# A change to a kernel

A Trainium2 kernel in raw Bass. Each change is traced through the code before it is run; then its result is given, and at the end why.

## The inputs

From the reference program:

~~~python
D_MODEL = 1024
BATCH = 1
SEQ = 512
DEPTH = 1
CHUNK = 64
N_META = 16
SB_HEADS = 4
SB_HEAD_DIM = 64
SB_WIDTH = SB_HEADS * SB_HEAD_DIM
SSM_WIDTH = D_MODEL // 2
SSM_GROUP = 16
SSM_GROUPS = SSM_WIDTH // SSM_GROUP
SSM_STATE = 64
FFN_DIM = ((8 * D_MODEL // 3 + 127) // 128) * 128
CONV_WIDTH = 3
Q_BLOCK = 128
N_BRANCH = 2
IN_WIDTH = 3 * SB_WIDTH + SSM_WIDTH + N_BRANCH * D_MODEL
RMS_EPS = 1e-6
DT_MIN = 1e-3
DT_MAX = 1e-1
A_RE_MAX = -1e-4
kernel_name = "hybrid_stickbreak_s5_convffn"
_drawn_inputs = setup_inputs
def setup_inputs(seed: int = 0) -> dict:
    key = jax.random.key(seed)
    ks = jax.random.split(key, 24)
    f32 = jnp.float32
    nrm = lambda k, shape, s: (jax.random.normal(k, shape, f32) * s).astype(f32)
    n_idx = jnp.arange(SSM_STATE, dtype=f32)
    log_step = jax.random.uniform(ks[8], (DEPTH, SSM_GROUPS), f32,
                                  math.log(DT_MIN), math.log(DT_MAX))
    return {
        "x": nrm(ks[0], (BATCH, SEQ, D_MODEL), 1.0),
        "meta_tokens": nrm(ks[1], (N_META, D_MODEL), 1.0),
        "norm1_g": 1.0 + nrm(ks[2], (DEPTH, D_MODEL), 0.01),
        "w_in": nrm(ks[3], (DEPTH, D_MODEL, IN_WIDTH), D_MODEL ** -0.5),
        "q_norm_g": 1.0 + nrm(ks[4], (DEPTH, SB_HEAD_DIM), 0.01),
        "k_norm_g": 1.0 + nrm(ks[5], (DEPTH, SB_HEAD_DIM), 0.01),
        "ssm_a_re": -0.5 * (1.0 + nrm(ks[6], (DEPTH, SSM_GROUPS, SSM_STATE), 0.01)),
        "ssm_a_im": math.pi * n_idx + nrm(ks[7], (DEPTH, SSM_GROUPS, SSM_STATE), 0.01),
        "ssm_log_step": log_step,
        "ssm_b_re": nrm(ks[9], (DEPTH, SSM_GROUPS, SSM_STATE, SSM_GROUP), (2 * SSM_GROUP) ** -0.5),
        "ssm_b_im": nrm(ks[10], (DEPTH, SSM_GROUPS, SSM_STATE, SSM_GROUP), (2 * SSM_GROUP) ** -0.5),
        "ssm_c_re": nrm(ks[11], (DEPTH, SSM_GROUPS, SSM_GROUP, SSM_STATE), (2 * SSM_STATE) ** -0.5),
        "ssm_c_im": nrm(ks[12], (DEPTH, SSM_GROUPS, SSM_GROUP, SSM_STATE), (2 * SSM_STATE) ** -0.5),
        "ssm_d": nrm(ks[13], (DEPTH, SSM_GROUPS, SSM_GROUP), 1.0),
        "w_glu": nrm(ks[14], (DEPTH, SSM_WIDTH, SSM_WIDTH), SSM_WIDTH ** -0.5),
        "b_glu": nrm(ks[15], (DEPTH, SSM_WIDTH), 0.01),
        "w_attn_proj": nrm(ks[16], (DEPTH, SB_WIDTH, D_MODEL), SB_WIDTH ** -0.5),
        "w_ssm_proj": nrm(ks[17], (DEPTH, SSM_WIDTH, D_MODEL), SSM_WIDTH ** -0.5),
        "w_o": nrm(ks[18], (DEPTH, D_MODEL, D_MODEL), D_MODEL ** -0.5),
        "norm2_g": 1.0 + nrm(ks[19], (DEPTH, D_MODEL), 0.01),
        "w_up": nrm(ks[20], (DEPTH, D_MODEL, 2 * FFN_DIM), D_MODEL ** -0.5),
        "conv_w": nrm(ks[21], (DEPTH, CONV_WIDTH, 2 * FFN_DIM), CONV_WIDTH ** -0.5),
        "conv_b": nrm(ks[22], (DEPTH, 2 * FFN_DIM), 0.01),
        "w_down": nrm(ks[23], (DEPTH, FFN_DIM, D_MODEL), FFN_DIM ** -0.5),
    }
def setup_inputs(seed=0):
    import zlib
    import numpy as np
    out = dict(_drawn_inputs(seed))
    spreads = {}
    factors = {'norm1_g': 8.0,
     'q_norm_g': 8.0,
     'k_norm_g': 8.0,
     'ssm_a_re': 64.0,
     'ssm_a_im': 40.408,
     'ssm_log_step': 40.328,
     'ssm_b_re': 57.776,
     'ssm_b_im': 57.92,
     'ssm_c_re': 57.32,
     'ssm_c_im': 57.576,
     'b_glu': 58.151,
     'norm2_g': 31.598,
     'conv_b': 32.596}
    for name, (base, spread) in spreads.items():
        noise = np.random.default_rng([zlib.crc32(name.encode()), seed]).standard_normal(out[name].shape)
        drawn = base * np.exp(spread * noise) if base else spread * noise
        out[name] = __import__('jax').numpy.asarray(drawn.astype(out[name].dtype))
    for name, factor in factors.items():
        out[name] = (out[name] * factor).astype(out[name].dtype)
    return out
~~~

## The kernel

This version passes the check below. Parts that the changes do not touch are left out, as marked.

~~~python
from contextlib import ExitStack
import concourse.bass as bass
from concourse import mybir
F32 = mybir.dt.float32
F32R = mybir.dt.float32r
BF16 = mybir.dt.bfloat16
ALU = mybir.AluOpType
ACT = mybir.ActivationFunctionType
P = 128
D = 1024
SEQ = 512
META = 16
L = META + SEQ
LATE0 = 12
LL = L - LATE0
HL, HLL = L // 2, LL // 2
KD = D // P
# ... lines 18 to 20 left out
GROUPS, GH, ST = 32, 16, 64
KS = SW // P
PAIRS = GROUPS // 2
# ... lines 24 to 31 stand in the diff
ROUNDS = 4
UT = 11
# ... lines 34 to 44 left out
Q_LAST = 512
(S_STEP, S_MAG, S_SIN, S_SINH, S_COS, S_TH, S_LST, S_LRE, S_N, S_FR, S_FI, S_D2, S_D4, S_DEN, S_NR,
 S_T1, S_T2) = range(17)
U_SSM, U_K, U_V, U_Q, U_GATE, U_GLU, U_PROJ, U_WO, U_UP, U_DOWN, U_END = \
    0, 4, 6, 8, 10, 26, 28, 36, 44, 88, 104
KEY0 = (0, 128, 256, 384, 400)
REGIONS = ((0, 0, 0, 12, 256), (0, 244, 1, 128, 256),
# ... lines 52 to 58 left out
Q_SPLIT = 256
# ... lines 60 to 86 left out
def hybrid_trunk(nc, x, meta_tokens, norm1_g, w_in, q_norm_g, k_norm_g, ssm_a_re, ssm_a_im,
                 ssm_log_step, ssm_b_re, ssm_b_im, ssm_c_re, ssm_c_im, ssm_d, w_glu, b_glu,
                 w_attn_proj, w_ssm_proj, w_o, norm2_g, w_up, conv_w, conv_b, w_down, out):
    u_dram = nc.dram_tensor("u_dram", (SW, T8, NC), F32, kind="Internal").ap()
    y_dram = nc.dram_tensor("y_dram", (SW, T8, NC), F32, kind="Internal").ap()
    ctx = ExitStack()
    with ctx:
        def alloc(stack, name, shape, dt=F32):
            return stack.enter_context(nc.sbuf_tensor(name, shape, dt))
        def sb(name, shape, dt=F32):
            return alloc(ctx, name, shape, dt)
        def sem(name):
            return ctx.enter_context(nc.semaphore(name))
        ps = ctx.enter_context(nc.psum_tensor("ps", [P, 8, 512], F32))
        raw = [sb(f"raw{i}", [P, UT * P]) for i in range(2)]
        hi = [sb(f"hi{i}", [P, UT * P], F32R) for i in range(2)]
        lo = [sb(f"lo{i}", [P, UT * P], F32R) for i in range(2)]
        xh = sb("xh", [P, KD, L], F32R)
        xl = sb("xl", [P, KD, L], F32R)
        hT = sb("hT", [P, KD, L])
        ident = sb("ident", [P, P])
# ... lines 108 to 115 stand in the diff
        start.close()
        mix = ExitStack()
        gates = alloc(mix, "gates", [P, 16 * LL])
        ta, tb, sq0, sq1 = (gates[:, 16 * LL - (i + 1) * L:16 * LL - i * L] for i in range(4))
        sq = [sq0, sq1]
        hout_end = 16 * LL - 4 * L
        HOUT = 2 * RP * (T8 + 1) * GH
        vT = [gates[:, i * L:(i + 1) * L] for i in range(2)]
        gate = [gates[:, i * LL:(i + 1) * LL] for i in range(16)]
# ... lines 125 to 130 stand in the diff
        pad = alloc(mix, "pad", [P, 4 * (L - LL)])
        vh = alloc(mix, "vh", [P, 5, SBW], F32R)
# ... lines 133 to 141 left out
        g1 = alloc(mix, "g1", [P, KD])
# ... lines 143 to 162 left out
        colc = alloc(early, "colc", [P, P])
        sm = alloc(early, "sm", [P, 17, PAIRS])
# ... lines 165 to 205 left out
        yo = [alloc(fin, f"yo{i}", [P, SEQ]) for i in range(2)]
# ... lines 207 to 211 left out
        unit_done = sem("unit_done")
        drained = sem("drained")
# ... lines 214 to 220 stand in the diff
        stack_full = sem("stack_full")
        cols_t = sem("cols_t")
        g1_set = sem("g1_set")
        cols_set = sem("cols_set")
        xt_ps = sem("xt_ps")
# ... lines 226 to 236 stand in the diff
        ct_set = sem("ct_set")
        pw_set = sem("pw_set")
# ... lines 239 to 317 left out
        dve_link = sem("dve_link")
        pool_link = sem("pool_link")
        def psum2(bank, width, part=slice(0, P)):
# ... lines 321 to 326 stand in the diff
                count[0] += 1
                ins.then_inc(link, 1)
# ... lines 329 to 347 left out
        def move_taps(eng, r):
# ... lines 349 to 351 left out
            eng.wait_ge(masks_set, 3)
# ... lines 353 to 358 left out
        def _(sp):
            def in_cols(c0):
                return w_in[0].rearrange("(k p) c -> p k c", p=P)[:, :, c0:c0 + P]
            def load(slot, parts):
                at = 0
                for src in parts:
                    n = src.shape[1] * src.shape[2]
                    sp.dma_start(raw[slot][:, at:at + n].rearrange("p (k c) -> p k c", c=src.shape[2]),
                                 src).then_inc(raw_in[slot], 16)
# ... lines 368 to 371 left out
            def source(unit):
# ... lines 373 to 382 left out
                if unit < U_PROJ:
                    c0 = 2 * P * (unit - U_GLU)
                    return halved(w_glu[0].rearrange("(k p) c -> p k c", p=P)[:, :, c0:c0 + 2 * P])
                if unit < U_WO:
                    c0 = P * (unit - U_PROJ)
                    return [w[0].rearrange("(k p) c -> p k c", p=P)[:, :, c0:c0 + P]
                            for w in (w_attn_proj, w_ssm_proj)]
                c0 = P * (unit - U_WO)
                return halved(w_o[0].rearrange("(k p) c -> p k c", p=P)[:, :, c0:c0 + P])
            def up_source(f, part):
                src = w_up[0].rearrange("(k p) c -> p k c", p=P)
                return halved(src[:, :, bass.ds(f * P + part * FFN, P)])
# ... lines 395 to 407 stand in the diff
                    .then_inc(bc_in, 16)
                for d in range(2):
                    sp.dma_start(cdup[:, c, :, d, :],
                                 c_in[0].rearrange("(t g) h p -> (g h) t p", g=8)).then_inc(bc_in, 16)
            rows = [(stack[:, 1, :], conv_w[0].rearrange("j (m c) -> (j m) c", c=P)[0:P, :]),
# ... lines 413 to 418 left out
            for dst, src in rows:
                sp.dma_start(dst, src).then_inc(par_in, 16)
            def u_write(r):
                sp.wait_ge(drained, r + 1)
                sp.dma_start(u_dram[r * P:(r + 1) * P], uy[:, r % 2]).then_inc(u_out[r], 16)
            def u_read(r):
                sp.wait_ge(u_out[r], 16)
                if r >= 2:
                    sp.wait_ge(y_ps, r - 1)
                src = u_dram[r * P:(r + 1) * P].rearrange("(g h) j c -> j h g c", h=GH)
                for j in range(T8):
                    p0 = GH * (T8 - 1 - j)
                    sp.dma_start(uc[p0:p0 + GH, r % 2], src[j]).then_inc(u_in[r], 16)
            def toep_move(r):
                move_taps(sp, r)
            def y_write(r):
                sp.wait_ge(yg_set, r + 1)
                dst = y_dram[r * P:(r + 1) * P].rearrange("(g h) j c -> j h g c", h=GH)
                for j in range(T8):
                    sp.dma_start(dst[j], yg[GH * j:GH * (j + 1)]).then_inc(y_out[r], 16)
            def y_read(_):
                for r in range(ROUNDS):
                    sp.wait_ge(y_out[r], 16 * T8)
                sp.wait_ge(st_set, ROUNDS)
                sp.wait_ge(y_ps, ROUNDS)
                sp.dma_start(yT[:], y_dram.rearrange("(r p) j c -> p r j c", p=P)).then_inc(y_in, 16)
            move = {"u_write": u_write, "u_read": u_read, "toep": toep_move, "y_write": y_write,
                    "y_read": y_read}
            for done in range(U_UP - 2):
                sp.wait_ge(lo_ready, done + 1)
# ... lines 449 to 451 left out
            with sp.Fori(0, KF) as f:
                for part in range(2):
                    sp.wait_ge(lo_ready, f * 2 + (U_UP - 1 + part))
                    load(part, up_source(f, part))
            def store(m, s):
                sp.wait_ge(yt_set, m + 1)
                dst = out[0].rearrange("(t p) c -> p t c", p=P)[:, :, bass.ds(m * P, P)]
                sp.dma_start(dst, yt[s][:]).then_inc(out_done[s], 16)
            def down_load(m):
                for half in range(2):
                    sp.wait_ge(lo_ready, m * 2 + (U_DOWN - 1 + half))
# ... lines 463 to 471 left out
            for s in range(2):
                sp.wait_ge(out_done[s], 16 * KD // 2)
        @block.gpsimd
        def _(pool):
            link = linker(pool, pool_link)
            pool.memset(stack[:, 0, :], 0.0).then_inc(stack_zero, 1)
            link(pool.memset(ident[:], 0.0))
            link(pool.affine_select(out=ident[:], in_=ident[:], compare_op=ALU.not_equal, fill=1.0,
                                    base=0, pattern=[[-1, P]], channel_multiplier=1))
            pool.memset(ones[:], 1.0).then_inc(masks_set, 1)
            pool.wait_ge(masks_set, 1)
            link(pool.memset(rot[:, 0, :, 0:1], 1.0))
            link(pool.memset(rot[:, 1, :, 0:1], 0.0))
# ... lines 485 to 489 left out
            pool.memset(pw[:, 1, 0, :], 0.0).then_inc(masks_set, 1)
            pool.wait_ge(masks_set, 2)
            link(pool.memset(toep[:], 0.0))
# ... lines 493 to 503 stand in the diff
                    n *= s
# ... lines 505 to 517 left out
            pool.wait_ge(small_v, 3)
# ... lines 519 to 534 left out
            def output_map(r):
# ... lines 536 to 546 left out
                link(pool.tensor_tensor(o[0], o[0], t, ALU.add))
                link(pool.tensor_tensor(o[1], a[0], b[1], ALU.mult))
                link(pool.tensor_tensor(t, a[1], b[0], ALU.mult))
                link(pool.tensor_tensor(o[1], o[1], t, ALU.subtract))
                pool.nop().then_inc(h_ready, 1)
            for j in range(6):
                square(j + 1, j)
            pool.wait_ge(pw_set, 1)
# ... lines 555 to 560 stand in the diff
            pool.nop().then_inc(rot_set, 1)
            pool.wait_ge(rot_set, 1)
# ... lines 563 to 574 left out
            first = Q_LAST - KEY0[4]
# ... lines 576 to 579 left out
            pool.affine_select(out=mask_last[:], in_=mask_last[:], compare_op=ALU.is_gt,
                               fill=NEG, base=first, pattern=[[1, META]],
                               channel_multiplier=-1).then_inc(masks_set, 1)
            pool.wait_ge(masks_set, 4)
# ... lines 584 to 599 left out
            for m in range(KD):
# ... lines 601 to 603 left out
                else:
                    pool.wait_ge(h_acc, m)
                    pool.tensor_tensor(acc[:], acc[:], sqh[m % 2][:], ALU.add).then_inc(h_acc, 1)
            def product(f, s):
                pool.wait_ge(silu_a, f + 1)
                pool.wait_ge(cv_v, f * 2 + 2)
                pool.tensor_tensor(cv[s][:, 1], cv[s][:, 0], cv[s][:, 1], ALU.mult)\
                    .then_inc(act_p, 1)
# ... lines 612 to 615 left out
        def _(act):
            link = linker(act, act_link)
            def split(unit, slot, n):
                act.wait_ge(raw_in[slot], (unit - slot) * 16 + 32)
                if not isinstance(unit, int) or unit >= 2:
                    act.wait_ge(unit_done, unit - 1)
                act.activation(hi[slot][:, 0:n * P], raw[slot][:, 0:n * P], ACT.Copy)\
                    .then_inc(hi_ready, 1)
# ... lines 624 to 632 left out
                .then_inc(stk_in, 16)
            act.preload_act_table_set("natural_log_exp_and_others")
# ... lines 635 to 661 stand in the diff
                act.wait_ge(drained, unit + 1)
                if i >= 2:
                    act.wait_ge(normed, i - 1)
                act.activation(sq[i % 2][:, 0:w], (kT if is_k else qT)[:, t, 0:w], ACT.Square)\
                    .then_inc(sq_ready, 1)
            def norm(i):
                is_k, t, _ = norm_of(i)
                w = L if is_k else LL
                act.wait_ge(ss_v, i + 1)
                link(act.activation(ta[:, 0:w], tb[:, 0:w], ACT.Ln))
                act.activation(ta[:, 0:w], ta[:, 0:w], ACT.Exp, scale=-0.5).then_inc(rs_a, 1)
            def prep(r):
# ... lines 674 to 677 left out
            def turn_v(t):
                act.wait_ge(v_t, t + 1)
                c0 = P * t
                act.activation(vh[:, 0:4, c0:c0 + P],
                               ps[:, 4, :].rearrange("p (k c) -> p k c", c=P), ACT.Copy)
                act.activation(vh[:, 4, c0:c0 + P], ps[:, 5, 0:P], ACT.Copy).then_inc(vh_set, 1)
            def readout(r):
# ... lines 685 to 696 left out
            def head_k(t):
# ... lines 698 to 700 left out
                act.activation(kh[:], kT[:, t], ACT.Copy).then_inc(kh_set, 1)
# ... lines 702 to 707 left out
            def scores(h):
                for two in (BANKS[0:2], BANKS[2:4]):
# ... lines 710 to 714 left out
                    for b in two:
                        o = bank_cols(b)
                        act.activation(aw[:, o], aw[:, o], ACT.Ln, bias=1.0).then_inc(z_ln, 1)
# ... lines 718 to 739 left out
            def values(h):
                act.wait_ge(av_ps, h + 1)
                part = slice(DH * (h % 2), DH * (h % 2) + DH)
                act.activation(atth[part, h // 2, 0:Q_SPLIT - LATE0],
                               ps[part, 4, 0:Q_SPLIT - LATE0], ACT.Copy)
                act.activation(atth[part, h // 2, Q_SPLIT - LATE0:LL], ps[part, 5, 0:L - Q_SPLIT],
                               ACT.Copy).then_inc(ath_set, 1)
            def gelu(i):
                if i == 0:
                    act.wait_ge(y_in, 16)
                for r in (2 * i, 2 * i + 1):
# ... lines 751 to 757 stand in the diff
                if unit >= U_GLU:
                    act.wait_ge(unit_done, unit + 1)
                    for mm in range(2):
# ... lines 761 to 763 left out
                        act.activation(halves(gt[mm][:], HL), psum2(2 * mm, HL), ACT.Sigmoid,
# ... lines 765 to 767 left out
                    for mm in range(2):
                        m = 2 * (unit - U_GLU) + mm
                        act.wait_ge(glu_val, m + 1)
                        act.activation(sh[:, m], gt[mm][:], ACT.Copy).then_inc(sh_set, 1)
# ... lines 772 to 788 left out
            def mixed_hi(m):
                act.wait_ge(m_sum, m + 1)
                act.activation(mh[:, m], ma[m % 2][:], ACT.Copy).then_inc(mh_set, 1)
# ... lines 792 to 801 left out
            for m in range(KD):
# ... lines 803 to 806 left out
                act.activation(xh[:, m, 0:LL], hT[:, m, LATE0:L], ACT.Copy,
                               scale=cols[:, COL_N2 + m:COL_N2 + m + 1]).then_inc(zh_set, 1)
                if m >= 2:
                    act.wait_ge(h_acc, m - 1)
                act.activation(sqh[m % 2][:], hT[:, m, LATE0:L], ACT.Square).then_inc(h_sq, 1)
# ... lines 812 to 816 left out
            act.activation(rb[:, 0:LL], rb[:, 0:LL], ACT.Exp, scale=-0.5).then_inc(r2_a, 1)
            act.preload_act_table_set("silu_and_others")
            def cast_product(f, s):
                act.wait_ge(act_p, f + 1)
                act.activation(ah[:, bass.ds(f, 1), :].rearrange("p a c -> p (a c)"), cv[s][:, 1],
                               ACT.Copy).then_inc(ah_set, 1)
            def up(f, s, tiles=KD):
                for part in range(2):
# ... lines 825 to 830 left out
                    act.activation(cv[s][:, part], ut[s][:, part, 2:2 + SEQ], ACT.Identity,
                                   bias=cols[:, bass.ds(m + COL_CB, 1)],
                                   scale=cols[:, bass.ds(m + COL_CW, 1)]).then_inc(cv_a, 1)
# ... lines 834 to 846 left out
            def turned(m, s, stored):
# ... lines 848 to 850 left out
                act.activation(yt[s][:], ps[:, 4 + s, :].rearrange("p (t c) -> p t c", c=P),
                               ACT.Copy).then_inc(yt_set, 1)
# ... lines 853 to 866 left out
        def _(dve):
            link = linker(dve, dve_link)
            def split(unit, slot, n):
                dve.wait_ge(hi_ready, unit + 1)
                dve.tensor_tensor(lo[slot][:, 0:n * P], raw[slot][:, 0:n * P],
                                  hi[slot][:, 0:n * P].bitcast(F32), ALU.subtract)\
                   .then_inc(lo_ready, 1)
            def newton(r, v, t, factor=1.0):
                link(dve.tensor_tensor(t, r, r, ALU.mult))
                link(dve.tensor_tensor(t, t, v, ALU.mult))
                link(dve.tensor_scalar(t, t, -0.5 * factor, 1.5 * factor, ALU.mult, ALU.add))
                return dve.tensor_tensor(r, r, t, ALU.mult)
            dve.wait_ge(stk_in, 16 * STK_DMAS)
            sr = slice(ROW_STEP, ROW_STEP + PAIRS)
            dve.tensor_copy(stack[sr, 0, :].rearrange("r (g p) -> r g p", g=2),
                            lst[sr].unsqueeze(2).broadcast_to([PAIRS, 2, ST]))\
               .then_inc(stack_full, 1)
# ... lines 884 to 902 stand in the diff
                link(dve.tensor_tensor(s(o), s(a), s(b), op))
            are = colc[:, ROW_ARE:ROW_ARE + PAIRS]
            aim = colc[:, ROW_AIM:ROW_AIM + PAIRS]
            dve.tensor_scalar(s(S_LRE), are, A_RE_MAX, None, ALU.min).then_inc(small_v, 1)
            dve.wait_ge(small_v, 1)
            dve.wait_ge(small_a, 1)
            link(dve.tensor_tensor(s(S_LST), s(S_LRE), s(S_STEP), ALU.mult))
            link(dve.tensor_tensor(s(S_TH), aim, s(S_STEP), ALU.mult))
            link(dve.tensor_scalar(s(S_N), s(S_TH), 1.0 / TWO_PI, ROUND_MAGIC, ALU.mult, ALU.add))
            link(dve.tensor_scalar(s(S_N), s(S_N), ROUND_MAGIC, None, ALU.subtract))
            for c in (CW1, CW2, CW3):
# ... lines 914 to 928 stand in the diff
            link(dve.reciprocal(s(S_DEN), s(S_DEN)))
            link(dve.tensor_tensor(skip_i[:], ident[0:GH, 0:GH].unsqueeze(1)
                                   .broadcast_to([GH, GROUPS, GH]),
                                   colc[0:GH, ROW_SKIP:ROW_SKIP + GROUPS].unsqueeze(2)
                                   .broadcast_to([GH, GROUPS, GH]), ALU.mult))
            def small(_):
                dve.wait_ge(small_a, 2)
                tt(S_T1, S_SINH, S_SINH, ALU.mult)
                link(dve.tensor_scalar(s(S_COS), s(S_T1), -2.0, 1.0, ALU.mult, ALU.add))
                dve.wait_ge(masks_set, 2)
# ... lines 939 to 951 left out
                dve.tensor_tensor(s(S_D2), s(S_D4), s(S_D4), ALU.mult).then_inc(small_v, 1)
                dve.wait_ge(small_v, 3)
# ... lines 954 to 972 left out
            def turns(_):
# ... lines 974 to 976 left out
                    extend_turns(dve, link, j, t)
                link(dve.tensor_copy(decay[:, :, 1:NC], sm[:, S_D2, :].unsqueeze(2)
# ... lines 979 to 988 stand in the diff
                if i:
                    dve.tensor_copy(cols[:], ps[:, 6, 0:NCOLS]).then_inc(cols_set, 1)
                    dve.wait_ge(cols_set, 1)
                    return
                for c in range(2):
                    src = ps[:, 4 + c, :].rearrange("p (r g h) -> p r g h", g=2, h=GH)
                    for g in range(2):
                        part = slice(ST * g, ST * g + ST)
                        ins = dve.tensor_scalar(ct[part, c], src[part, :, g, :], 1.0 - 2.0 * c,
                                                None, ALU.mult)
                ins.then_inc(ct_set, 1)
            def norm(i):
                is_k, tile, _ = norm_of(i)
# ... lines 1002 to 1005 left out
                dve.tensor_scalar(halves(tb[:, 0:2 * w], w), psum2(4, w), 1.0 / DH, EPS, ALU.mult,
                                  ALU.add).then_inc(ss_v, 1)
# ... lines 1008 to 1012 left out
            def prep(r):
# ... lines 1014 to 1024 left out
            def state(r):
# ... lines 1026 to 1058 left out
                forward(1, ALU.add).then_inc(st_set, 1)
            def turn_v(t):
# ... lines 1061 to 1064 left out
                dve.tensor_tensor(vl[:, 4, c], ps[:, 5, 0:P], vh[:, 4, c].bitcast(F32),
                                  ALU.subtract).then_inc(vl_set, 1)
            def readout(r):
# ... lines 1068 to 1081 left out
            def scores(h):
# ... lines 1083 to 1090 left out
                for two in (BANKS[0:2], BANKS[2:4]):
# ... lines 1092 to 1097 left out
                    for b in two:
                        o = bank_cols(b)
                        dve.scalar_tensor_tensor(aw[:, o], aw[:, o], 2.0,
                                                 ps[:, 4 + b, 0:BANK_COLS[b]],
                                                 ALU.mult, ALU.subtract).then_inc(z_abs, 1)
                for n, b in enumerate(BANKS):
                    dve.wait_ge(z_ln, AB * h + n + 1)
                    o = bank_cols(b)
                    dve.scalar_tensor_tensor(aw[:, o], ps[:, 4 + b, 0:BANK_COLS[b]], 0.0,
                                             aw[:, o], ALU.max, ALU.add).then_inc(soft_set, 1)
# ... lines 1108 to 1173 left out
            steps = {"spread": spread, "columns": columns, "small": small, "powers": powers,
# ... lines 1175 to 1198 left out
            for m in range(KD):
# ... lines 1200 to 1211 left out
                dve.tensor_tensor(halves(mb[m % 2][:], HLL), psum2(b + 2, HLL),
                                  halves(gate[KD + m], HLL), ALU.mult).then_inc(m_gated, 1)
# ... lines 1214 to 1221 left out
            for m in range(KD):
                unit = U_WO + m
                dve.wait_ge(unit_done, unit + 1)
                dve.tensor_tensor(halves(hT[:, m, LATE0:L], HLL), psum2(4 + 2 * (m % 2), HLL),
                                  halves(hT[:, m, LATE0:L], HLL), ALU.add).then_inc(h_set, 1)
# ... lines 1227 to 1237 left out
            newton(rb[:, 0:LL], nv[:], sqh[0][:]).then_inc(r2_set, 1)
            dve.wait_ge(r2_set, 1)
            def product_lo(f, s_):
                dve.wait_ge(ah_set, f + 1)
                at = bass.ds(f, 1)
                dve.tensor_tensor(al[:, at, :].rearrange("p a c -> p (a c)"), cv[s_][:, 1],
                                  ah[:, at, :].bitcast(F32).rearrange("p a c -> p (a c)"),
                                  ALU.subtract).then_inc(al_set, 1)
            def up(f, s_, tiles=KD):
                for part in range(2):
# ... lines 1248 to 1250 left out
                    dve.tensor_tensor(halves(ut[s_][:, part], HLL), psum2(4 * s_ + 2 * part, HLL),
                                      halves(rb[:, 0:LL], HLL), ALU.mult).then_inc(up_v, 1)
# ... lines 1253 to 1274 left out
            def down(m, s_):
# ... lines 1276 to 1281 left out
                dve.tensor_tensor(yo[s_][:], ps[:, s_, :],
                                  hT[:, bass.ds(m, 1), META:L].rearrange("p a c -> p (a c)"),
                                  ALU.add).then_inc(y_add, 1)
# ... lines 1285 to 1292 left out
        def _(pe):
            def three(outs, weights, acts, start, stop):
                for i, (w, a) in enumerate(((0, 0), (0, 1), (1, 0))):
                    for c, o in enumerate(outs):
                        ins = pe.matmul(o, weights[w], acts(a, c), start=start and i == 0,
                                        stop=stop and i == 2)
                return ins
# ... lines 1300 to 1310 stand in the diff
                                                     col0 + (c + 1) * width],
                                k == 0, k == count - 1)
                return ins
            pe.wait_ge(masks_set, 1)
            pe.wait_ge(stack_full, 1)
            pe.wait_ge(stk_in, 16 * STK_DMAS)
# ... lines 1317 to 1339 stand in the diff
                if i:
                    pe.wait_ge(par_in, 16 * PAR_DMAS)
                    pe.transpose(ps[:, 6, 0:P], stack[:, 1, :], ident[:])
                    n2 = NCOLS - P
                    pe.transpose(ps[:, 6, P:P + n2], stack[0:n2, 2, :], ident[0:n2, 0:n2])\
# ... lines 1345 to 1352 left out
            def norm(i):
# ... lines 1354 to 1360 left out
            def prep(r):
# ... lines 1362 to 1386 left out
            def readout(r):
# ... lines 1388 to 1397 left out
            def turn_v(t):
                pe.wait_ge(drained, U_V + t + 1)
                for kb in range(5):
# ... lines 1401 to 1408 stand in the diff
                for bank in BANKS:
                    if bank == 0:
                        ins.then_inc(z_part, 1)
                        for s_, n in used45:
                            pe.wait_ge(s_, n)
                    mine = [g for g in REGIONS if g[0] == bank]
                    for n, (_, c0, kb, q0, q1) in enumerate(mine):
                        for i, (kk, qq) in enumerate(((kh, qzh), (kh, qzl), (kl, qzh))):
                            ins = pe.matmul(ps[:, 4 + bank, c0:c0 + q1 - q0],
# ... lines 1418 to 1450 left out
            def values(h):
# ... lines 1452 to 1455 left out
                for low, bank, origin in ((True, 4, LATE0), (False, 5, Q_SPLIT)):
                    mine = [g for g in REGIONS if (g[4] == Q_SPLIT) == low]
# ... lines 1458 to 1466 left out
            steps = {"spread": spread, "columns": columns,
                     "norm": norm, "prep": prep, "state": state, "readout": readout,
                     "scores": scores, "suffix": suffix, "values": values, "turn_v": turn_v}
            def run(name, i):
                if name == "scores" and i == 0:
                    pe.wait_ge(masks_set, 4)
                if (name in ("norm", "turn_v", "prep", "state")
                        or (name, i) == ("columns", 0)):
                    for s_, n in used45:
                        pe.wait_ge(s_, n)
                if name in ("spread", "prep", "readout", "scores") or (name, i) == ("columns", 1):
                    for s_, n in used67:
# ... lines 1479 to 1485 stand in the diff
                    used67[:] = [(cols_set, 1)]
                if name == "norm":
                    used45[:] = [(ss_v, i + 1)]
                if name == "turn_v":
                    used45[:] = [(vl_set, i + 1)]
                if name == "prep":
                    used45[:] = [(win_set, i + 1)]
                    used67[:] = [(kern_set, i + 1)]
# ... lines 1494 to 1497 left out
                if name == "values":
                    used45[:] = [(atl_set, i + 1)]
                    used67[:] = []
# ... lines 1501 to 1505 left out
                return glu_sig, 2 * (unit - U_GLU) + 2
            for unit in range(U_PROJ):
# ... lines 1508 to 1515 stand in the diff
                    pe.wait_ge(*left(unit - 1))
                bank = 2 * slot
                x_pair = (xh, xl)
                if glu:
                    pe.wait_ge(gl_set, KS)
                    for mm in range(2):
                        ins = product(slot, mm, KS, 2 * mm, HL, (gh, gl), 0, stride=2)
# ... lines 1523 to 1529 stand in the diff
                        run(name, i)
            def attention_part(m):
# ... lines 1532 to 1539 left out
            def space_part(m):
                product(m % 2, 2, KS, 6 - 4 * (m % 2), HLL, (sh, sl), LATE0).then_inc(unit_done, 1)
# ... lines 1542 to 1549 left out
            for m in range(KD):
# ... lines 1551 to 1556 left out
                product(unit % 2, 0, KD, 4 + 2 * (m % 2), HLL, (mh, ml), 0,
                        ready=ml_set if m == 0 else None).then_inc(unit_done, 1)
# ... lines 1559 to 1628 left out
~~~

## The check

Each version is built for the chip and then run in the instruction-level simulator with its race detector on. The run must end, and the outputs must be finite and agree with the reference within bounds. A version can fail by a data race, a semaphore race, a deadlock, NaN or inf, wrong values, a read of memory that it has not written, or a refusal by the build. The simulator fills memory that was never written with NaN and refuses most reads of bytes that still belong to an earlier tile.

## Change 1, to the kernel above

~~~diff
--- before.py
+++ after.py
@@ -24,8 +24,9 @@
 FFN = 2816
 KF = FFN // P
 EPS = 1e-6
-TT_ROWS = 88
-NTT = L // TT_ROWS
+NXT = SEQ // P
+COL_A = META + 2 * P
+XPARTS = ((0, COL_A), (COL_A, L))
 T8 = 8
 NC = L // T8
 RP = PAIRS // 4
@@ -108,8 +109,9 @@
         ones = sb("ones", [P, P])
         cols = sb("cols", [P, NCOLS])
         rb = sb("rb", [P, L])
+        rt = sb("rt", [P, 3, NXT + 1])
         start = ExitStack()
-        xtok = alloc(start, "xtok", [P, NTT, D])
+        xtok = alloc(start, "xtok", [P, NXT + 2, D])
         stack = alloc(start, "stack", [P, 3, P])
         gain = alloc(start, "gain", [KD, P])
         cdup = alloc(start, "cdup", [P, 2, 4, 2, ST])
@@ -125,6 +127,8 @@
         qk = ExitStack()
         qT = alloc(qk, "qT", [P, 2, L])
         kT = alloc(qk, "kT", [P, 2, L])
+        diag = kT[:].rearrange("p a b -> p (a b)")[:, 0:(NXT + 1) * P]\
+            .rearrange("p (i c) -> p i c", c=P)
         qk.close()
         ma = [alloc(mix, f"ma{i}", [P, LL]) for i in range(2)]
         mb = [alloc(mix, f"mb{i}", [P, LL]) for i in range(2)]
@@ -214,7 +218,7 @@
         par_in = sem("par_in")
         stk_in = sem("stk_in")
         bc_in = sem("bc_in")
-        x_in = [sem(f"x_in{i}") for i in range(3)]
+        x_in = [sem(f"x_in{i}") for i in range(NXT + 1)]
         masks_set = sem("masks_set")
         stack_zero = sem("stack_zero")
         gain_in = sem("gain_in")
@@ -226,11 +230,11 @@
         xt_copied = sem("xt_copied")
         xh_set = sem("xh_set")
         x_ready = sem("x_ready")
-        x_sq = sem("x_sq")
-        x_acc = sem("x_acc")
+        ss_set = sem("ss_set")
+        rt_v = sem("rt_v")
+        rt_a = sem("rt_a")
+        diag_set = sem("diag_set")
         rb_ps = sem("rb_ps")
-        rb_v = sem("rb_v")
-        rb_a = sem("rb_a")
         rb_set = sem("rb_set")
         small_a = sem("small_a")
         small_v = sem("small_v")
@@ -321,6 +325,10 @@
             return ps[part, bank:bank + 2, 0:width]
         def halves(ap, width):
             return ap.rearrange("p (b c) -> p b c", c=width)
+        def x_bank(part, k):
+            return k if part == 0 else 4 + k % 4
+        def x_copies(n):
+            return (n + 1) // 2
         def linker(eng, link):
             count = [0]
             def wait_for(ins):
@@ -395,13 +403,14 @@
             def down_source(m, half):
                 src = w_down[0].rearrange("(k p) c -> p k c", p=P)[:, half * UT:(half + 1) * UT, :]
                 return halved(src[:, :, bass.ds(m * P, P)])
-            sp.dma_start(xtok[META:TT_ROWS, 0, :], x[0, 0:TT_ROWS - META, :]).then_inc(x_in[0], 16)
-            sp.dma_start(xtok[0:META, 0, :], meta_tokens).then_inc(x_in[0], 16)
-            rest = x[0, TT_ROWS - META:SEQ, :].rearrange("(i p) d -> p i d", p=TT_ROWS)
-            for i in range(2):
-                sp.dma_start(xtok[0:TT_ROWS, 1 + i, :], rest[:, i, :]).then_inc(x_in[1], 16)
-            sp.dma_start(xtok[0:TT_ROWS, 3:NTT, :], rest[:, 2:NTT - 1, :]).then_inc(x_in[2], 16)
+            def x_load(i):
+                sp.dma_start(xtok[:, i, :], x[0, i * P:(i + 1) * P, :]).then_inc(x_in[i], 16)
+            sp.dma_start(xtok[0:META, NXT, :], meta_tokens).then_inc(x_in[NXT], 16)
+            x_load(0)
+            x_load(1)
             load(0, source(0))
+            x_load(2)
+            x_load(3)
             load(1, source(1))
             for c, (b_in, c_in) in enumerate(((ssm_b_re, ssm_c_re), (ssm_b_im, ssm_c_im))):
                 sp.dma_start(braw[:, c], b_in[0].rearrange("(r g) p h -> (g p) r h", g=2))\
@@ -493,11 +502,6 @@
             link(pool.memset(decay[:], 0.0))
             pool.memset(xst[:], 0.0).then_inc(masks_set, 1)
             pool.wait_ge(masks_set, 3)
-            for k in range(KD):
-                pool.wait_ge(xt_copied, k + 1)
-                if k >= 2:
-                    pool.wait_ge(x_acc, k - 1)
-                pool.tensor_tensor(kT[:, k % 2], hT[:, k], hT[:, k], ALU.mult).then_inc(x_sq, 1)
             def tmp(*shape):
                 n = 1
                 for s in shape:
@@ -555,6 +559,8 @@
             pool.wait_ge(b_set, 1)
             input_map(0)
             pool.wait_ge(ct_set, 1)
+            pool.wait_ge(xt_ps, 2 * KD)
+            pool.wait_ge(ss_set, NXT + 1)
             output_map(0)
             for j in range(5):
                 extend_turns(pool, link, j, pt)
@@ -635,27 +641,41 @@
             act.wait_ge(small_v, 1)
             act.activation(sm[:, S_STEP, :], colc[:, ROW_STEP:ROW_STEP + PAIRS], ACT.Exp)\
                 .then_inc(small_a, 1)
+            act.wait_ge(g1_set, 1)
+            def token_squares(i):
+                n = P if i < NXT else META
+                act.wait_ge(x_in[i], 16)
+                act.activation(xtok[0:n, NXT + 1, :], xtok[0:n, i, :], ACT.Square,
+                               accum_out=rt[0:n, 0, i:i + 1]).then_inc(ss_set, 1)
+            def turned_x(part, k):
+                c0, c1 = XPARTS[part]
+                src = ps[:, x_bank(part, k), 0:c1 - c0]
+                act.wait_ge(xt_ps, part * KD + k + 1)
+                act.activation(xh[:, k, c0:c1], src, ACT.Copy, scale=g1[:, k:k + 1])\
+                    .then_inc(xh_set, 1)
+                if k % 2 == 0:
+                    act.activation(hT[:, k, c0:c1], src, ACT.Copy).then_inc(xt_copied, 1)
+            token_squares(NXT)
+            for k in range(KD):
+                turned_x(0, k)
+            token_squares(0)
+            token_squares(1)
             split(0, 0, KD)
-            act.wait_ge(g1_set, 1)
+            token_squares(2)
             for k in range(KD):
-                act.wait_ge(xt_ps, k + 1)
-                act.activation(halves(hT[:, k], HL), psum2(4 + 2 * (k % 2), HL), ACT.Copy)\
-                    .then_inc(xt_copied, 1)
-                act.activation(halves(xh[:, k], HL), psum2(4 + 2 * (k % 2), HL), ACT.Copy,
-                               scale=g1[:, k:k + 1]).then_inc(xh_set, 1)
-                if k == 4:
-                    split(1, 1, KD)
-                if k == 5:
-                    act.wait_ge(small_v, 2)
-                    act.activation(sm[:, S_MAG, :], sm[:, S_LST, :], ACT.Exp)
-                    act.activation(sm[:, S_SIN, :], sm[:, S_TH, :], ACT.Sin)
-                    act.activation(sm[:, S_SINH, :], sm[:, S_TH, :], ACT.Sin, scale=0.5)\
-                        .then_inc(small_a, 1)
+                turned_x(1, k)
+                if k == 1:
+                    token_squares(3)
+            act.wait_ge(rt_v, 1)
+            link(act.activation(rt[:, 2], rt[:, 1], ACT.Ln))
+            act.activation(rt[:, 2], rt[:, 2], ACT.Exp, scale=-0.5).then_inc(rt_a, 1)
+            split(1, 1, KD)
+            act.wait_ge(small_v, 2)
+            act.activation(sm[:, S_MAG, :], sm[:, S_LST, :], ACT.Exp)
+            act.activation(sm[:, S_SIN, :], sm[:, S_TH, :], ACT.Sin)
+            act.activation(sm[:, S_SINH, :], sm[:, S_TH, :], ACT.Sin, scale=0.5)\
+                .then_inc(small_a, 1)
             act.preload_act_table_set("natural_log_exp_and_others")
-            def spread(_):
-                act.wait_ge(rb_v, 1)
-                link(act.activation(rb[:], kT[:, 0], ACT.Ln))
-                act.activation(rb[:], rb[:], ACT.Exp, scale=-0.5).then_inc(rb_a, 1)
             def squares(i):
                 is_k, t, unit = norm_of(i)
                 w = L if is_k else LL
@@ -751,7 +771,7 @@
                     act.activation(gh[:, r].rearrange("p (c j) -> p c j", j=T8),
                                    yT[:, r].rearrange("p j c -> p c j"), ACT.Copy)\
                         .then_inc(gh_set, 1)
-            steps = {"spread": spread, "norm": norm, "prep": prep, "readout": readout,
+            steps = {"norm": norm, "prep": prep, "readout": readout,
                      "scores": scores,
                      "suffix": suffix, "values": values, "gelu": gelu, "turn_v": turn_v}
             def evacuate(unit):
@@ -884,19 +904,16 @@
             dve.wait_ge(cols_t, 1)
             dve.tensor_copy(g1[:], ps[:, 0, P:P + KD]).then_inc(g1_set, 1)
             link(dve.tensor_copy(colc[:], ps[:, 0, 0:P]))
-            def x_lo(k):
-                dve.wait_ge(xh_set, k + 1)
-                dve.scalar_tensor_tensor(xl[:, k], hT[:, k], g1[:, k:k + 1],
-                                         xh[:, k].bitcast(F32), ALU.mult, ALU.subtract)\
+            def turned_x(part, k):
+                c0, c1 = XPARTS[part]
+                src = ps[:, x_bank(part, k), 0:c1 - c0]
+                if k % 2:
+                    dve.wait_ge(xt_ps, part * KD + k + 1)
+                    dve.tensor_copy(hT[:, k, c0:c1], src)
+                dve.wait_ge(xh_set, part * KD + k + 1)
+                dve.scalar_tensor_tensor(xl[:, k, c0:c1], src, g1[:, k:k + 1],
+                                         xh[:, k, c0:c1].bitcast(F32), ALU.mult, ALU.subtract)\
                    .then_inc(x_ready, 1)
-            def add_square(k):
-                dve.wait_ge(x_sq, k + 1)
-                if k == 0:
-                    dve.tensor_copy(qT[:, 0], kT[:, 0]).then_inc(x_acc, 1)
-                else:
-                    dve.wait_ge(x_acc, k)
-                    dve.tensor_tensor(qT[:, 0], qT[:, 0], kT[:, k % 2], ALU.add)\
-                       .then_inc(x_acc, 1)
             def s(i):
                 return sm[:, i, :]
             def tt(o, a, b, op):
@@ -914,15 +931,23 @@
                 link(dve.scalar_tensor_tensor(s(S_TH), s(S_N), -c, s(S_TH), ALU.mult, ALU.add))
             dve.tensor_scalar(s(S_TH), s(S_TH), PI_BELOW, -PI_BELOW, ALU.min, ALU.max)\
                .then_inc(small_v, 1)
+            for k in range(KD):
+                turned_x(0, k)
             split(0, 0, KD)
-            dve.wait_ge(g1_set, 1)
             for k in range(KD):
-                x_lo(k)
-                if k:
-                    add_square(k - 1)
-                if k == 4:
-                    split(1, 1, KD)
-            add_square(KD - 1)
+                turned_x(1, k)
+            dve.wait_ge(ss_set, NXT + 1)
+            dve.tensor_scalar(rt[:, 1], rt[:, 0], 1.0 / D, EPS, ALU.mult, ALU.add)\
+               .then_inc(rt_v, 1)
+            dve.wait_ge(rt_v, 1)
+            dve.wait_ge(rt_a, 1)
+            link(newton(rt[:, 2], rt[:, 1], rt[:, 0]))
+            for i in range(NXT + 1):
+                n = P if i < NXT else META
+                ins = dve.tensor_scalar(diag[0:n, i, 0:n], ident[0:n, 0:n], rt[0:n, 2, i:i + 1],
+                                        None, ALU.mult)
+            ins.then_inc(diag_set, 1)
+            split(1, 1, KD)
             tt(S_T1, S_LRE, S_LRE, ALU.mult)
             link(dve.tensor_tensor(s(S_T2), aim, aim, ALU.mult))
             tt(S_DEN, S_T1, S_T2, ALU.add)
@@ -979,10 +1004,9 @@
                                      .broadcast_to([P, PAIRS, NC - 1])))
             def spread(_):
                 dve.wait_ge(rb_ps, 1)
-                dve.tensor_scalar(halves(kT[:, 0], HL), psum2(6, HL), 1.0 / D, EPS, ALU.mult,
-                                  ALU.add).then_inc(rb_v, 1)
-                dve.wait_ge(rb_a, 1)
-                newton(rb[:], kT[:, 0], kT[:, 1]).then_inc(rb_set, 1)
+                for part, (c0, c1) in enumerate(XPARTS):
+                    ins = dve.tensor_copy(rb[:, c0:c1], ps[:, 6 + part, 0:c1 - c0])
+                ins.then_inc(rb_set, 1)
                 dve.wait_ge(rb_set, 1)
             def columns(i):
                 dve.wait_ge(cols_t, 2 + i)
@@ -1300,11 +1324,11 @@
             def wtile(slot, i, n=1):
                 return [w[slot][:, i * P:(i + n) * P] for w in (hi, lo)]
             def product(slot, tile0, count, bank, width, pair, col0, ready=None, first=0,
-                        stride=1, total=None):
+                        stride=1, total=None, seen=0):
                 total = count if total is None else total
                 for k in range(count):
                     if ready is not None:
-                        pe.wait_ge(ready, first + k + 1)
+                        pe.wait_ge(ready, seen + first + k + 1)
                     ins = three([ps[:, bank + c, 0:width] for c in range(2)],
                                 wtile(slot, tile0 + k * stride),
                                 lambda a, c: pair[a][:, first + k, col0 + c * width:
@@ -1317,23 +1341,30 @@
             pe.wait_ge(gain_in, 16)
             pe.transpose(ps[:, 0, 0:P], stack[:, 0, :], ident[:])
             pe.transpose(ps[:, 0, P:P + KD], gain[:], ident[0:KD, 0:KD]).then_inc(cols_t, 1)
-            rows = slice(0, TT_ROWS)
-            for n, x_sem in ((32, x_in[0]), (32, x_in[1]), (16, x_in[2])):
-                pe.wait_ge(x_sem, n)
-            for k in range(KD):
-                if k >= 2:
-                    pe.wait_ge(xt_copied, k - 1)
-                    pe.wait_ge(xh_set, k - 1)
-                b = 4 + 2 * (k % 2)
-                for i in range(NTT):
-                    c0 = (i % 3) * TT_ROWS
-                    ins = pe.transpose(ps[:, b + i // 3, c0:c0 + TT_ROWS],
-                                       xtok[rows, i, k * P:(k + 1) * P], ident[rows, rows])
+            def turn_x(part, k):
+                mine = ((NXT, 0), (0, META), (1, META + P)) if part == 0 else ((2, 0), (3, P))
+                if k == 0:
+                    for i, _ in mine:
+                        pe.wait_ge(x_in[i], 16)
+                if part == 0 and k == 0:
+                    pe.wait_ge(g1_set, 1)
+                if part == 1:
+                    pe.wait_ge(x_ready, 5 + k)
+                    pe.wait_ge(xt_copied, x_copies(5 + k))
+                for i, c0 in mine:
+                    n = P if i < NXT else META
+                    ins = pe.transpose(ps[:, x_bank(part, k), c0:c0 + n],
+                                       xtok[0:n, i, k * P:(k + 1) * P], ident[0:n, 0:n])
                 ins.then_inc(xt_ps, 1)
+            for part in range(2):
+                for k in range(KD):
+                    turn_x(part, k)
             def spread(_):
-                pe.wait_ge(x_acc, KD)
-                for c in range(2):
-                    ins = pe.matmul(ps[:, 6 + c, 0:HL], ones[:], qT[:, 0, c * HL:(c + 1) * HL],
+                pe.wait_ge(diag_set, 1)
+                for i, bank, c0 in ((NXT, 6, 0), (0, 6, META), (1, 6, META + P), (2, 7, 0),
+                                    (3, 7, P)):
+                    n = P if i < NXT else META
+                    ins = pe.matmul(ps[:, bank, c0:c0 + n], ones[0:n, :], diag[0:n, i, 0:n],
                                     start=True, stop=True)
                 ins.then_inc(rb_ps, 1)
             def columns(i):
@@ -1401,8 +1432,8 @@
                     ins = pe.transpose(ps[:, 4 + kb // 4, (kb % 4) * P:(kb % 4 + 1) * P],
                                        vT[t][:, KEY0[kb]:KEY0[kb] + P], ident[:])
                 ins.then_inc(v_t, 1)
-            used45 = [(xt_copied, KD), (xh_set, KD)]
-            used67 = [(xt_copied, KD), (xh_set, KD)]
+            used45 = [(xt_copied, KD), (x_ready, 2 * KD)]
+            used67 = [(xt_copied, KD), (x_ready, 2 * KD)]
             def scores(h):
                 pe.wait_ge(kl_set, h // 2 + 1)
                 pe.wait_ge(ql_set, h + 1)
@@ -1479,7 +1510,7 @@
                         pe.wait_ge(s_, n)
                 steps[name](i)
                 if name == "spread":
-                    used67[:] = [(rb_v, 1)]
+                    used67[:] = [(rb_set, 1)]
                 if name == "columns" and i == 0:
                     used45[:] = [(ct_set, 1)]
                 if name == "columns" and i == 1:
@@ -1508,8 +1539,6 @@
                 slot = unit % 2
                 glu = U_GLU <= unit
                 pe.wait_ge(lo_ready, unit + 1)
-                if unit == 0:
-                    pe.wait_ge(small_v, 1)
                 if unit >= 2:
                     pe.wait_ge(*left(unit - 2))
                 if glu:
@@ -1523,7 +1552,7 @@
                 else:
                     ready = x_ready if unit == 0 else None
                     width, col0 = (HL, 0) if unit < U_Q else (HLL, LATE0)
-                    ins = product(slot, 0, KD, bank, width, x_pair, col0, ready=ready)
+                    ins = product(slot, 0, KD, bank, width, x_pair, col0, ready=ready, seen=KD)
                 ins.then_inc(unit_done, 1)
                 for name, i in STEPS.get(unit, []):
                     if name in steps:
~~~

### Trace

1. Hunks in diff order.
- Constants: `TT_ROWS`, `NTT` go; `NXT`=4, `COL_A`=16+256=272, `XPARTS`=((0,272),(272,528)).
- Buffers: new `rt` [128,3,5]; `xtok` becomes 4+2=6 slots of 1024; `diag` views `kT`.
- Semaphores: five `x_in`; `ss_set`, `rt_v`, `rt_a`, `diag_set` in; `x_sq`, `x_acc`, `rb_v`, `rb_a` out.
- Helpers `x_bank`, `x_copies`.
- SP: one load per token block, meta in slot 4.
- Pool: square loop removed; two waits before `output_map(0)`.
- ACT: `token_squares`, `turned_x`, the `rt` logarithm; `split(1)` and the sines move; `spread` goes.
- DVE: `turned_x`, `rt` statistics, `diag`; `spread` copies banks 6 and 7.
- PE: `product` gains `seen`; `turn_x` uses banks 0 to 7; `spread` multiplies by `diag`; `used45`, `used67` change; the unit 0 wait on `small_v` goes.

2. Space and lifetime of `xtok`. Old `NTT` = 528/88 = 6, so the size stays 24576 bytes per partition. `start` holds `xtok` 24576, `stack` 1536, `gain` 512 and `cdup` 4096, in all 30720, while `gates` is 16*516*4 = 33024. So `kT`, and with it `diag`, lies beyond `xtok` if the stacks place tensors in order. `hout_end` is 8256-2112 = 6144 elements, exactly the end of `xtok`; the 1152 elements before it meet slots 4 and 5. `pool.wait_ge(xt_ps, 2 * KD)` and `pool.wait_ge(ss_set, NXT + 1)` cover the transposes and the squares. Where the left-out `tmp` places its bytes is not visible.

3. Loads. Slots 0 to 3 have 128 rows each, `x[0, i*P:(i+1)*P]`, reaching row 512 = `SEQ`. Each has its own semaphore, one DMA each, and waiters ask for 16. No two DMAs share a count.

4. First transposes into bank 0. What stood there? PE put the parameters there: `pe.transpose(ps[:, 0, 0:P], stack[:, 0, :], ident[:])`, then columns 128 to 135. DVE reads them in two instructions: `dve.tensor_copy(g1[:], ps[:, 0, P:P + KD]).then_inc(g1_set, 1)`, then `link(dve.tensor_copy(colc[:], ps[:, 0, 0:P]))`. The increment of `g1_set` belongs to the first; the second starts after it.

5. What does PE hold before overwriting? `turn_x(0, 0)` waits `x_in[4]`, `x_in[0]`, `x_in[1]` and `pe.wait_ge(g1_set, 1)`. `x_bank(0, 0)` is 0, so the first transpose writes `ps[:, 0, 0:16]`, then 16 to 143 and 144 to 271. That covers columns 0 to 127, which `colc` is still to read. The `x_in` DMAs are issued on SP with no wait on DVE, so they order nothing here. The `dve_link` count is incremented by the `colc` copy, but no printed PE line waits on it. Before the change, x transposes used banks 4 to 7, and bank 0 was reused at unit 0 after `pe.wait_ge(small_v, 1)`, an increment DVE makes after the `colc` copy. That wait was removed and `g1_set` does not stand in for it. The pair is unordered, on the same bytes.

6. Can timing make it harmless? The large x loads may well land after `colc` is read, so values could survive. No semaphore carries that order, however, and a detector that follows ordering sees a read and a write on two engines with nothing between.

7. Later reuse of banks. Part 1, k=0 writes bank 4, held by part 0, k=4: waits are `x_ready` 5 and `xt_copied` `x_copies(5)`=3, the copies of k=0,2,4. Part 1, k=4 waits 9 and 5, covering part 1, k=0; k=7 waits 12 and 6. Odd tiles' `hT` copies precede `x_ready` on DVE. These reuses close.

8. ACT and DVE reading one bank. For odd k, DVE's `dve.tensor_copy(hT[:, k, c0:c1], src)` and ACT's `xh` activation both wait only `xt_ps`, so both may read bank k at once. For even k, `xh_set` releases DVE's read of `src` while ACT makes its second read for `hT`. The Trainium skill's PSUM page says any two different engines on the same bank and quadrant collide, reads against reads included. The old `x_lo` read `hT` from SBUF, not PSUM. This is a second unordered access, though whether the simulator counts two reads is not stated.

9. `rt`. `token_squares(NXT)` has n=16 and writes `accum_out=rt[0:16, 0, 4:5]`; blocks 0 to 3 write all 128 rows of columns 0 to 3. Then `dve.tensor_scalar(rt[:, 1], rt[:, 0], ...)` reads 128 rows of five columns. Who writes `rt[16:128, 0, 4]`? The name is new with this change, and the diff adds no memset of it. Those 112 values are never written, so unwritten memory is read on every schedule. `diag` takes only `rt[0:n, 2, i:i + 1]`, so those rows would not reach the output. A real fault, but later in the run than step 5.

10. Deadlock check. ACT: squares of slot 4, eight part 0 tiles, squares 0 and 1, `split(0)`, squares 2, part 1 with squares 3. DVE: part 0, `split(0)`, part 1, then `ss_set` 5, reached by then. PE needs only x loads, `g1_set`, `x_ready` and `xt_copied`. ACT waits `rt_v` after part 1; DVE gives it and waits `rt_a`; then both do `split(1)`. `small_v` 2 comes earlier on DVE. No cycle shows.

11. Product counts. Unit 0 waits `seen + first + k + 1` = 9 to 16 on `x_ready`, 16 in total from two parts of eight. Widths 272 and 256 fit a 512-column bank, and `spread` fills banks 6 and 7 in the same split, so `rb` receives 528 columns. `newton` overwrites `rt[:, 0]` only after DVE consumed it. These hold.

12. Weighing. Three faults stand: the unordered write of bank 0 against the `colc` read, the shared bank reads, and the unwritten rows of `rt`. The first is met earliest, at the first x transpose, and depends on no timing if ordering is what is judged. The `rt` read follows after all sixteen tiles. A data race on PSUM bank 0 is the forecast, with the unwritten read the alternative should the detector judge only by actual overlap.

Verdict before the run: it fails with a data race (chance of passing: 4 in 100).

### Result

The version failed with a data race.

~~~text
PsumBankConflict: PSUM bank conflict (core 0): PE WRITE(ps) and the earlier DVE READ(ps) both use PSUM bank 0, partitions 0-31, and nothing orders them: the earlier instruction is DVE instruction #3 and engine PE is only synchronized with DVE instructions through #2.
Prior Instruction I-1644 : DVE TensorCopy out=[dt.float32@colc_set:[[128, 128], [1, 128]]] in=[dt.float32@ps_set:[[4096, 128], [1, 128]]]  update:S[dve_link]++1
Current Instruction I-2803 :  PE Matmult wait:S[g1_set]>=1 out=[dt.float32@ps_set:[[4096, 128], [1, 16]]] in=[dt.float32@ident_set:[[128, 16], [1, 16]], dt.float32@xtok_set+4096:[[6144, 16], [1, 128]]] start_tensor_calc=True stop_tensor_calc=True is_transpose=True tile_size=(32, 128) tile_position=(0, 0) 
~~~

## Trying a fix

Step 5 found it: PE I-2803 writes bank 0 after `g1_set` reaches 1, DVE instruction #2; the `colc` read, I-1644, is #3. `g1_set` must follow both reads. Steps 8 and 9 name two more slips, mended too; squares sharing scratch get a wait.

~~~diff
--- before.py
+++ after.py
@@ -646,4 +646,6 @@
                 n = P if i < NXT else META
                 act.wait_ge(x_in[i], 16)
+                if i < NXT:
+                    act.wait_ge(ss_set, i + 1)
                 act.activation(xtok[0:n, NXT + 1, :], xtok[0:n, i, :], ACT.Square,
                                accum_out=rt[0:n, 0, i:i + 1]).then_inc(ss_set, 1)
@@ -652,8 +654,8 @@
                 src = ps[:, x_bank(part, k), 0:c1 - c0]
                 act.wait_ge(xt_ps, part * KD + k + 1)
+                if k % 2 == 0:
+                    act.activation(hT[:, k, c0:c1], src, ACT.Copy).then_inc(xt_copied, 1)
                 act.activation(xh[:, k, c0:c1], src, ACT.Copy, scale=g1[:, k:k + 1])\
                     .then_inc(xh_set, 1)
-                if k % 2 == 0:
-                    act.activation(hT[:, k, c0:c1], src, ACT.Copy).then_inc(xt_copied, 1)
             token_squares(NXT)
             for k in range(KD):
@@ -903,13 +905,13 @@
                .then_inc(stack_full, 1)
             dve.wait_ge(cols_t, 1)
+            link(dve.memset(rt[:, 0], 0.0))
+            link(dve.tensor_copy(colc[:], ps[:, 0, 0:P]))
             dve.tensor_copy(g1[:], ps[:, 0, P:P + KD]).then_inc(g1_set, 1)
-            link(dve.tensor_copy(colc[:], ps[:, 0, 0:P]))
             def turned_x(part, k):
                 c0, c1 = XPARTS[part]
                 src = ps[:, x_bank(part, k), 0:c1 - c0]
+                dve.wait_ge(xh_set, part * KD + k + 1)
                 if k % 2:
-                    dve.wait_ge(xt_ps, part * KD + k + 1)
                     dve.tensor_copy(hT[:, k, c0:c1], src)
-                dve.wait_ge(xh_set, part * KD + k + 1)
                 dve.scalar_tensor_tensor(xl[:, k, c0:c1], src, g1[:, k:k + 1],
                                          xh[:, k, c0:c1].bitcast(F32), ALU.mult, ALU.subtract)\
~~~

With `colc` copied first, `g1_set` covers both reads of bank 0. `xh_set` now follows every ACT read of a tile, and DVE reads only after it. The memset makes all 128 rows of `rt[:, 0]` finite, before ACT passes `g1_set`. The squares run in the order 4, 0, 1, 2, 3, so their counts match and no cycle appears. The remaining risk is Pool scratch in left-out lines overlapping `xtok`. Chance of passing: 77 in 100.

The patched version passed the check.

The pass bears out moving `g1_set` behind both reads; on a chip the patched version was not run. That hunk cures the fault. It is not the only way: a PE wait for `small_v` 1 before the first transpose would order the pair too, since DVE raises it after the `colc` copy. The swapped copies, the memset and the `ss_set` wait had no run alone, so the runs do not show that the check needs them. Given up: DVE's reads of a tile no longer overlap ACT's, on odd and even tiles alike, an overlap that the rule named in step 8 forbids on a chip.

## Why change 1 failed

The rule comes from the message and the Trainium skill's PSUM page: two engines may not touch one PSUM bank and quadrant unordered. A wait on a count that an engine's compute instruction raises orders the writer behind that engine's compute instructions up to the one that raised it, not behind its later ones.

In the passing kernel x transposes used banks 4 to 7, and PE returned to bank 0 only at unit 0, after `pe.wait_ge(small_v, 1)`. The change moved x transposes onto bank 0 ahead of unit 0, with `g1_set` as their only wait on DVE. It also deleted the `small_v` wait, which at unit 0 would have come too late for them.

A chip is exposed too: an overlapping TensorE write and VectorE read raises `PSUM_COLLISION` and mostly gives wrong read data, and a write that lands before the read would replace the parameters. Whether the x loads land early enough for an overlap was not measured.

The trace in hindsight. The forecast was right. Steps 4 and 5 decided it, and they hold. Step 6's doubt is settled: the checker judges order, whatever the load timing.

Step 2 rests on an assumed allocation order and on left-out lines for what lies before `hout_end`.

The failing run stopped before it could test step 8's double reads or step 9's unwritten rows of `rt`. The patched version removes both: ACT raises `xh_set` after its last read of a tile and DVE reads only behind it, and `dve.memset(rt[:, 0], 0.0)` fills the rows. Its pass does not show whether the checker would have refused either.

The trace did not examine successive squares writing one `xtok` slot, which the patched version orders by `act.wait_ge(ss_set, i + 1)`.

To carry over. When a change moves a PSUM writer onto a bank that held something else, list every earlier access by another engine to that bank and quadrant. Check that the writer is ordered behind the last of them on each engine, by an increment that this access or something ordered after it makes. Look also at what any wait that the change deletes used to order.
